# A change to a kernel

A Trainium2 kernel in raw Bass. Each change is traced through the code before it is run; then its result is given, and at the end why.

## The inputs

From the reference program:

~~~python
D_MODEL = 1024
BATCH = 1
SEQ = 512
DEPTH = 1
RWKV_HEAD_DIM = 64
RWKV_HEADS = D_MODEL // (2 * RWKV_HEAD_DIM)
RWKV_WIDTH = RWKV_HEADS * RWKV_HEAD_DIM
DECAY_LORA = 64
ICLR_LORA = 64
GATE_LORA = 128
GN_EPS = 64e-5
N_DIR = 2
DA_HEAD_DIM = 64
DA_HEADS = D_MODEL // (4 * DA_HEAD_DIM)
DA_V_DIM = 2 * DA_HEAD_DIM
DA_QK_WIDTH = DA_HEADS * 2 * DA_HEAD_DIM
DA_V_WIDTH = DA_HEADS * DA_V_DIM
SUBLN_EPS = 1e-5
Q_BLOCK = 128
ROPE_THETA = 500000.0
ROPE_DIM = DA_HEAD_DIM // 4
D_FF = 4 * D_MODEL
PLE_DIM = 256
N_BRANCH = 2
RMS_EPS = 1e-6
RWKV_COLS = 3 * RWKV_WIDTH + N_DIR * DECAY_LORA + N_DIR * ICLR_LORA + GATE_LORA
DA_COLS = 2 * DA_QK_WIDTH + DA_V_WIDTH
GATE_COLS = N_BRANCH * D_MODEL
IN_COLS = RWKV_COLS + DA_COLS + GATE_COLS
CTX_LEN = 256
GRID_W = 64
RET_HEADS = 4
RET_DK = 128
RET_DV = 128
RET_CHUNK = 128
RET_W = RET_HEADS * RET_DV
RET_SCALE = RET_DK ** -0.5
ATT_HEADS = 8
ATT_KV_HEADS = 2
ATT_GROUP = ATT_HEADS // ATT_KV_HEADS
ATT_HD = 64
EPS = 1e-6
def setup_inputs(seed=0):
    out = dict(first_inputs(seed))
    for name, value in second_inputs(seed + 1).items():
        if name != "x":
            out[name + "_2"] = value
    return out
def setup_inputs(seed=0):
    import zlib
    import numpy as np
    out = dict(_drawn_inputs(seed))
    spreads = {}
    factors = {'rwkv_w2': 8.0,
     'rwkv_a2': 7.043,
     'rwkv_k_k': 4.258,
     'rwkv_k_a': 3.56,
     'rwkv_ln_w': 4.355,
     'rwkv_ln_b': 8.0,
     'da_lk1': 5.232,
     'da_lq2': 5.833,
     'da_lk2': 8.0,
     'da_subln_w': 2.758,
     'norm_ple': 8.0,
     'c_ctx_2': 3.975,
     'norm1_g_2': 8.0,
     'norm2_g_2': 22.745,
     'ret_gn_g_2': 8.0,
     'q_norm_g_2': 8.0,
     'k_norm_g_2': 8.0,
     'final_norm_g_2': 7.596}
    for name, (base, spread) in spreads.items():
        noise = np.random.default_rng([zlib.crc32(name.encode()), seed]).standard_normal(out[name].shape)
        drawn = base * np.exp(spread * noise) if base else spread * noise
        out[name] = jnp.asarray(drawn.astype(out[name].dtype))
    for name, factor in factors.items():
        out[name] = (out[name] * factor).astype(out[name].dtype)
    return out
~~~

## The kernel

This version passes the check below. Parts that the changes do not touch are left out, as marked.

~~~python
from contextlib import ExitStack
import numpy as np
import concourse.bass as bass
from concourse import mybir
F32 = mybir.dt.float32
F32R = mybir.dt.float32r
ALU = mybir.AluOpType
ACT = mybir.ActivationFunctionType
AX_X = mybir.AxisListType.X
P = 128
D = 1024
T = 512
TC = 256
KT = D // P
# ... lines 15 to 21 left out
FF_GROUPS = 4
# ... lines 23 to 53 left out
def shape_constants():
# ... lines 55 to 67 left out
    before = [lambda row, col: row < col, lambda row, col: row > col]
# ... lines 69 to 71 left out
    for n in (1, 2, 4, 8, 16, 32):
        joined = (i[:, None] % 64 // (2 * n) == t64 // (2 * n)) & (i[:, None] % 64 // n != t64 // n)
# ... lines 74 to 90 left out
    row, col = (t // 64).astype(f), (t % 64).astype(f)
# ... lines 92 to 104 left out
STREAM = ([("w_da", n, 1, 8, True) for n in DA_ORDER] + [("w_rwkv", 12, 3, 8, True), ("w_rwkv", 0, 12, 8, True)]
# ... lines 106 to 118 left out
TILES = [(name, first + j, kt, split) for name, first, n, kt, split in STREAM for j in range(n)]
WEIGHTS = {name: (max(t for m, t, _, _ in TILES if m == name) + 1, kt) for name, _, kt, _ in TILES}
SBUF_END = 229344
RAW_SLOTS = 4
# ... lines 123 to 129 left out
class Job:
    def __init__(self, weight, moving, width=T, unit=None, bank=None):
        self.weight, self.moving, self.width, self.unit, self.bank = weight, moving, width, unit, bank
        self.key = weight if unit is None else (weight, unit)
        self.kt = TILES[weight][2] if unit is None else len(moving)
class Program:
    def __init__(self, nc, ctx, dram):
        self.nc, self.ctx, self.dram = nc, ctx, dram
        self.pair = [ctx.enter_context(nc.psum_tensor(f"pair{i}", [P, 1024], F32)) for i in range(4)]
        self.bank = [self.pair[i // 2][:, 512 * (i % 2):512 * (i % 2) + 512] for i in range(8)]
        raw_start = -(-(SBUF_END - nc.sbuf_bytes_remaining) // 32) * 32
        self.raw = self.tile("w_raw", [P, RAW_SLOTS, 1024])
        self.raw_low = nc.alloc_sbuf_tensor_at("w_raw_low", [P, RAW_SLOTS, 1024], F32R, offset=raw_start)
        self.raw_landed = [self.sem(f"raw_landed{i}") for i in range(RAW_SLOTS)]
        self.hi_made, self.lo_made = self.sem("w_hi_made"), self.sem("w_lo_made")
        self.job_done = self.sem("job_done")
        self.sum_squared, self.sum_added, self.sum_done, self.sum_log, self.sum_rstd, self.sum_hi, self.sum_lo = (
            self.sem("sum_" + k) for k in ("sq", "acc", "done", "log", "rstd", "hi", "lo"))
# ... lines 148 to 156 left out
        self.split_no = {}
        self.last_job = {}
    def sem(self, name):
        return self.ctx.enter_context(self.nc.semaphore(name))
# ... lines 161 to 165 left out
    def stage_sems_kept(self, prefix, names):
        return {k: self.sem(prefix + k) for k in names}
    def tile(self, name, shape, dtype=F32, ctx=None, side=None):
        return (ctx or self.ctx).enter_context(self.nc.sbuf_tensor(name, shape, dtype, side=side))
    def room(self, start, end):
        at = [self.room_start + int(1024 * start)]
        def tile(name, shape, dtype=F32):
            size = 4
            for n in shape[1:]:
                size *= n
            here = at[0]
            at[0] += -(-size // 32) * 32
            assert at[0] <= min(self.room_start + 1024 * end, SBUF_END), (name, at[0])
            return self.nc.alloc_sbuf_tensor_at(name, shape, dtype, offset=here)
        return tile
    def plan(self, jobs):
        self.first_job = self.jobs
        self.first_split = len(self.seq)
        for job in jobs:
            if job.key not in self.last_job:
# ... lines 186 to 188 left out
                if TILES[job.weight][3]:
# ... lines 190 to 196 left out
                    self.split_no[job.key] = len(self.seq)
# ... lines 198 to 200 left out
        n = 1 if key in self.units else 2
        before = [self.half_at[key] + i - 2 * SPLIT_SLOTS for i in range(n)]
        return max([self.last_job[self.half_user[h]] for h in before if h >= 0], default=0)
    def slot(self, key):
# ... lines 205 to 213 stand in the diff
            old = w - RAW_SLOTS
            if old >= 0 and TILES[old][3]:
                sp.wait_ge(self.lo_made, self.raw_free(old))
            elif old >= 0:
                sp.wait_ge(self.job_done, self.last_job[old])
            sp.dma_start(self.raw[:, w % RAW_SLOTS, 0:kt * P], self.dram[name][tile])\
                .then_inc(self.raw_landed[w % RAW_SLOTS], 16)
        self.streamed = max(self.streamed, min(until, len(TILES)))
    def landed(self, w):
        return self.raw_landed[w % RAW_SLOTS], 16 * (w // RAW_SLOTS + 1)
    def source(self, key):
# ... lines 225 to 229 left out
class Stage:
# ... lines 231 to 249 left out
    def late(self, n):
# ... lines 251 to 253 left out
def gemm_block(pr, hi, lo, stages, first_ahead=(), pe_after=nothing, act_after=nothing, dve_after=nothing, sp_after=nothing,
# ... lines 255 to 257 left out
    pr.plan([stage.jobs[n] for stage, n in order])
    first, first_split, splits, end = pr.first_job, pr.first_split, len(pr.seq) - pr.first_split, pr.taken
    behind()
    batches, at = [], 0
# ... lines 262 to 267 left out
    def bank(g):
        return job_of[g].bank if job_of[g].bank is not None else pr.bank[(first_bank + turns.index(g)) % BANKS]
# ... lines 270 to 277 left out
    with nc.Block() as block:
        @block.sync
        def _(sp):
# ... lines 281 to 288 left out
        def _(pe):
            pe_first(pe)
            for batch in batches:
# ... lines 292 to 300 left out
                for k, g in [(k, g) for i in range(len(pieces)) for g in batch for k in range(edges[i], edges[i + 1])]:
# ... lines 302 to 306 left out
                    slot, col = pr.slot(job.key)
# ... lines 308 to 319 left out
        def _(pool):
# ... lines 321 to 324 left out
        def _(act):
            split = split_before
            def cast():
                nonlocal split
                key = pr.seq[first_split + split]
                source, made = pr.source(key)
# ... lines 331 to 333 left out
                slot, col = pr.slot(key)
# ... lines 335 to 344 left out
        def _(dve):
            split = split_before
            def low():
                nonlocal split
                key = pr.seq[first_split + split]
                source, _ = pr.source(key)
                slot, col = pr.slot(key)
                cols = slice(col, col + source.shape[-1])
                dve.wait_ge(pr.hi_made, pr.split_no[key])
                nc.vector.tensor_tensor(lo[:, slot, cols], source, hi[:, slot, cols].bitcast(F32), ALU.subtract).then_inc(pr.lo_made, 1)
                split += 1
# ... lines 356 to 365 left out
class DiffAttention:
    def __init__(self, pr, Q, x, scratch, turned_room, out_hi, out_lo):
        self.pr, self.Q, self.out_hi, self.out_lo = pr, Q, out_hi, out_lo
# ... lines 369 to 372 left out
        self.probT, self.oT, self.small, self.lam = (
            scratch("da_" + k, shape) for k, shape in (("probT", [P, TB, T]), ("oT", [P, 4, T]), ("small", [P, 2, 8]), ("lam", [P, 8])))
# ... lines 375 to 379 left out
    def unit(self, slot):
# ... lines 381 to 388 left out
    def load(self, pool):
        nc, dram = self.pr.nc, self.pr.dram
# ... lines 391 to 403 left out
        pr, nc, s, Q = self.pr, self.pr.nc, self.s, self.Q
# ... lines 405 to 455 left out
        pr, nc, s = self.pr, self.pr.nc, self.s
# ... lines 457 to 498 left out
    def dve(self, dve, slot):
        pr, nc, s, Q, small = self.pr, self.pr.nc, self.s, self.Q, self.small
# ... lines 501 to 527 left out
        pr, nc, s = self.pr, self.pr.nc, self.s
# ... lines 529 to 554 left out
        self.pr, self.jobs, self.Q, self.beside, self.norm, self.x_in, self.consts_in, self.rstd = (
            pr, jobs, Q, beside, norm, x_in, consts_in, rstd)
# ... lines 557 to 610 left out
        self.pr, self.jobs, self.U, self.pad, self.beside, self.spill, self.rstd = pr, jobs, U, pad, beside, spill, rstd
        self.gates, self.activations = gates, activations
        self.scaled, self.own, self.added, self.zeroed = (pr.opening("shift_" + k) for k in ("scaled", "own", "added", "zeroed"))
# ... lines 614 to 618 left out
        pr, nc = self.pr, self.pr.nc
# ... lines 620 to 628 left out
    def add(self, dve, n):
        pr, nc, pad, t = self.pr, self.pr.nc, self.pad, RWKV_ORDER[n]
        U = self.U(t)
        dve.wait_ge(self.own, n + 1)
        nc.vector.scalar_tensor_tensor(U, pad[:, n % 2, 0:T], pr.param("mu_prev")(t), U, ALU.mult, ALU.add).then_inc(self.added, 1)
        dve.wait_ge(self.added, 2 * n + 1)
        nc.vector.scalar_tensor_tensor(U, pad[:, n % 2, 2:T + 2], pr.param("mu_next")(t), U, ALU.mult, ALU.add).then_inc(self.added, 1)
# ... lines 636 to 656 left out
    def __init__(self, pr, x, x_hi=None, x_lo=None, gain=None):
        self.pr, self.x, self.gain, self.x_hi, self.x_lo = pr, x, gain, x_hi, x_lo
        self.use, self.split = pr.sum_uses, pr.sum_splits
# ... lines 660 to 668 left out
        pr, nc, u = self.pr, self.pr.nc, self.use
# ... lines 670 to 681 left out
        pr = self.pr
# ... lines 683 to 685 left out
        one = pr.sum_sq[:, 0, :] if k == 1 else pr.sum_acc[:, :]
        pr.nc.vector.tensor_tensor(pr.sum_acc[:, :], one, pr.sum_sq[:, k % 2, :], ALU.add).then_inc(pr.sum_added, 1)
    def pool(self, pool):
        pr, nc, u = self.pr, self.pr.nc, self.use
# ... lines 690 to 701 left out
        pr, nc, u = self.pr, self.pr.nc, self.use
# ... lines 703 to 707 left out
        pr, nc, u = self.pr, self.pr.nc, self.use
# ... lines 709 to 711 left out
        pr, nc, u = self.pr, self.pr.nc, self.use
        act.wait_ge(pr.sum_done, u + 1)
        nc.scalar.activation(rstd, pr.bank[7], ACT.Ln, scale=1.0 / D, bias=pr.eps(0)).then_inc(pr.sum_log, 1)
    def finish_exp(self, act, rstd):
        pr, nc, u = self.pr, self.pr.nc, self.use
        act.wait_ge(pr.sum_log, u + 1)
        nc.scalar.activation(rstd, rstd, ACT.Exp, scale=-0.5).then_inc(pr.sum_rstd, 1)
# ... lines 719 to 728 left out
        self.pr, self.x, self.rstd, self.out_gain, self.first = pr, x, rstd, out_gain, first
# ... lines 730 to 732 left out
        self.squared, self.added, self.summed, self.log, self.made = (
            lambda n: (pr.sum_squared, KT * u + n), lambda n: (pr.sum_added, (KT - 2) * u + n), lambda n: (pr.sum_done, u + n),
            lambda n: (pr.sum_log, u + n), lambda n: (pr.sum_rstd, u + n))
# ... lines 736 to 743 left out
        pr, nc = self.pr, self.pr.nc
        k, half = self.steps[i]
# ... lines 746 to 757 left out
        pr, nc, cols = self.pr, self.pr.nc, self.cols(half)
# ... lines 759 to 763 left out
        pr, nc = self.pr, self.pr.nc
# ... lines 765 to 773 left out
        pr, nc, cols = self.pr, self.pr.nc, self.cols(half)
# ... lines 775 to 795 left out
        pr, nc, u = self.pr, self.pr.nc, self.use
# ... lines 797 to 799 left out
        x, hi, _ = self.parts(k)
        nc.scalar.activation(hi, x, ACT.Copy, scale=self.gain(k)).then_inc(pr.sum_hi, 1)
# ... lines 802 to 806 left out
        pr, nc = self.pr, self.pr.nc
# ... lines 808 to 817 left out
        self.pr, self.w, self.s = pr, pr.taken, len(pr.seq)
        cols, slot = slice(0, TILES[self.w][2] * P), pr.halves // 2 % SPLIT_SLOTS
        self.raw, self.hi, self.lo = pr.raw[:, self.w % RAW_SLOTS, cols], hi[:, slot, cols], lo[:, slot, cols]
    def high(self, act):
        act.wait_ge(*self.pr.landed(self.w))
        self.pr.nc.scalar.copy(self.hi, self.raw).then_inc(self.pr.hi_made, 1)
    def low(self, dve):
        dve.wait_ge(self.pr.hi_made, self.s + 1)
        self.pr.nc.vector.tensor_tensor(self.lo, self.raw, self.hi.bitcast(F32), ALU.subtract).then_inc(self.pr.lo_made, 1)
# ... lines 827 to 835 left out
        self.pr, self.first, self.parts, self.rstd, self.w_hi, self.staged, self.spill = pr, first, parts, rstd, w_hi, staged, spill
        self.hi_made, self.lo_made, self.out, self.stored = (pr.sem("gate_" + k) for k in ("hi", "lo", "out", "stored"))
# ... lines 838 to 848 left out
        at, pair = self.point_of[j] + 3, self.point_of[j] + 3 - self.start_of_pairs
# ... lines 850 to 858 left out
    def bank(self, j):
        return self.pr.bank[0 if j == 2 else 3]
    def pe(self, pe, point):
        pr, nc = self.pr, self.pr.nc
        for at in self.tiles[point]:
# ... lines 864 to 876 left out
    def high(self, act, j):
        pr = self.pr
        act.wait_ge(*pr.landed(self.first + j))
        if j >= 2:
            act.wait_ge(pr.job_done, pr.last_job[self.first + j - 2])
        pr.nc.scalar.copy(self.w_hi[:, j % 2, :], self.weight(j)).then_inc(self.hi_made, 1)
    def low(self, dve, j):
        dve.wait_ge(self.hi_made, j + 1)
        self.pr.nc.vector.tensor_tensor(self.weight_low(j), self.weight(j), self.w_hi[:, j % 2, :].bitcast(F32), ALU.subtract).then_inc(self.lo_made, 1)
    def act(self, act, point):
        pr = self.pr
# ... lines 888 to 891 left out
        pr = self.pr
# ... lines 893 to 938 left out
        both = lambda p: [(d, dirs[d][p % 2]) for d in range(2)]
# ... lines 940 to 1452 left out
                def added(p, d):
                    a = dirs[d][p % 2]
                    dve.wait_ge(s["li"], 4 * p + 2 * d + 1)
                    nc.vector.tensor_tensor(a["Lc"][:, :, :], a["Lc"][:, :, :], wide(c["ident64"]), ALU.add).then_inc(s["li"], 1)
# ... lines 1457 to 1590 left out
        self.pr, self.A, self.B, self.out_hi, self.out_lo = pr, A, B, out_hi, out_lo
# ... lines 1592 to 1596 left out
        self.small, self.qgain = room("at_small", [P, 4, 4]), spare[1]("at_qgain", [P, 1])
# ... lines 1598 to 1634 left out
        pr, nc, c, s = self.pr, self.pr.nc, self.pr.c, self.s
# ... lines 1636 to 1650 left out
        pr, nc, s = self.pr, self.pr.nc, self.s
# ... lines 1652 to 1664 left out
        pr, nc, s = self.pr, self.pr.nc, self.s
# ... lines 1666 to 1670 left out
        pr, nc, s = self.pr, self.pr.nc, self.s
# ... lines 1672 to 1694 left out
        pr, nc, s = self.pr, self.pr.nc, self.s
# ... lines 1696 to 1705 left out
        pr, nc, c, s = self.pr, self.pr.nc, self.pr.c, self.s
# ... lines 1707 to 1743 left out
        pr, nc, c, s = self.pr, self.pr.nc, self.pr.c, self.s
# ... lines 1745 to 1779 left out
        pr, nc, c, s = self.pr, self.pr.nc, self.pr.c, self.s
# ... lines 1781 to 1826 left out
        self.pr, self.V = pr, V
# ... lines 1828 to 1833 left out
        (self.rope_in, self.landed, self.rate, self.lg, self.cw_made, self.exp, self.made, self.sin, self.cos, self.roped, self.centring_made) = (
            pr.sem("decay_" + k) for k in ("rope_in", "in", "rate", "lg", "cw", "exp", "made", "sin", "cos", "roped", "centring"))
# ... lines 1836 to 1867 left out
        for half in range(2):
# ... lines 1869 to 1903 left out
        nc, both = self.pr.nc, self.strip[:, h % 2, 384:512]
# ... lines 1905 to 1908 left out
def second_attention(pr, V, W, A, B, a_hi, a_lo, o, sq, decays, low, high, room, spare):
# ... lines 1910 to 1912 left out
    if True:
# ... lines 1914 to 1918 left out
        S = t("scores", [P, 2, TB, T])
# ... lines 1920 to 1924 left out
        if True:
# ... lines 1926 to 1998 left out
            def act_work(act, cast):
# ... lines 2000 to 2026 left out
                for h in range(H):
                    j = h - 1
                    for d in range(2):
                        if h:
                            act.wait_ge(s["o"], h)
                        nc.scalar.activation(dq[:, d, :], steps[:, d, :], ACT.Exp,
                                             scale=sm[:, 5, 4 * d + h:4 * d + h + 1]).then_inc(s["e2"], 1)
# ... lines 2034 to 2140 left out
        self.pr, self.U, self.u_gate, self.g2, self.rstd, self.y_hi, self.y_lo = pr, U, u_gate, g2, rstd, y_hi, y_lo
# ... lines 2142 to 2208 left out
class MergeDa(Stage):
# ... lines 2210 to 2241 left out
    def late(self, n):
        return n >= 3
class MergeRwkv(Stage):
# ... lines 2245 to 2259 left out
    def low(self, dve, n):
        dve.wait_ge(self.hi, n + 1)
        self.pr.nc.vector.tensor_tensor(self.m_lo[:, n, :], self.G[:, 8 + n, :], self.m_hi[:, n, :].bitcast(F32), ALU.subtract)\
            .then_inc(self.lo, 1)
# ... lines 2264 to 2276 left out
    def late(self, n):
# ... lines 2278 to 2321 left out
class Modulation:
# ... lines 2323 to 2336 left out
    def load(self, pool):
        for i in range(MOD_PARTS * KT):
            if i >= MOD_SLOTS:
                pool.wait_ge(self.added, self.used(i - MOD_SLOTS))
            pool.dma_start(self.w[:, i % MOD_SLOTS, :], self.pr.dram["w_mod"][i]).then_inc(self.landed[i % MOD_SLOTS], 16)
    def add(self, dve, n):
        nc, total = self.pr.nc, len(self.steps)
        for j in range(min(total, total * n // self.spread), min(total, total * (n + 1) // self.spread)):
            part, k, row = self.steps[j]
            i = KT * part + k
            acc, w, c = self.acc[:, row, :], self.w[:, i % MOD_SLOTS, :], self.cc[:, row, k:k + 1]
            dve.wait_ge(self.landed[i % MOD_SLOTS], 16 * (i // MOD_SLOTS + 1))
            combo = self.combos.index((part, row))
            if k == 0:
                if part:
                    dve.wait_ge(self.transposed, combo if part > 1 else row + 1)
                nc.vector.tensor_scalar(acc, w, c, None, ALU.mult).then_inc(self.added, 1)
            else:
                dve.wait_ge(self.added, j - (1 if part < 2 else 0))
                nc.vector.scalar_tensor_tensor(acc, w, c, acc, ALU.mult, ALU.add).then_inc(self.added, 1)
            if k == KT - 1:
                dve.wait_ge(self.added, j + 1)
                if combo:
                    dve.wait_ge(self.summed, combo)
                nc.vector.transpose(self.turned[:, :], acc).then_inc(self.transposed, 1)
                dve.wait_ge(self.transposed, combo + 1)
                nc.vector.tensor_reduce(self.sums[:, combo, :], self.turned[:, :].rearrange("p (b i) -> p b i", i=32), AX_X, ALU.add)\
                    .then_inc(self.summed, 1)
    def begin(self, dve):
        self.pr.nc.vector.tensor_reduce(self.select[:, :], self.pr.c["ident"].rearrange("p (a j) -> p j a", j=32), AX_X, ALU.add)\
            .then_inc(self.made, 1)
    def reduce(self, pe, combo):
        pe.wait_ge(self.summed, combo + 1)
        pe.wait_ge(self.made, 1)
        part, row = self.combos[combo]
# ... lines 2372 to 2377 left out
    def finish(self, dve):
# ... lines 2379 to 2385 left out
        for i, (row, part, gain) in enumerate(((0, 1, "norm1"), (1, 1, "norm1"), (0, 4, "norm2"))):
            nc.vector.scalar_tensor_tensor(pr.gains[:, i, :], pr.mod[:, row, KT * part:KT * (part + 1)], 1.0,
# ... lines 2388 to 2390 left out
        nc.vector.tensor_tensor(pr.gains[:, 4, :], pr.param_cols("norm_final"), pr.param_cols("norm_final"), ALU.mult)\
            .then_inc(self.made, 1)
        dve.wait_ge(self.made, 8)
        nc.vector.tensor_scalar_add(pr.gains[:, 4, :], pr.gains[:, 4, :], RMS_EPS).then_inc(self.made, 1)
# ... lines 2395 to 2402 stand in the diff
        x_hi, x_lo = parts
        early, late = slice(0, TC), slice(TC, T)
        quarter = lambda k, cols: [(x_hi[:, k + i, cols], x_lo[:, k + i, cols]) for i in range(KT // 2)]
        self.moving = {"b11": quarter(0, early), "b21": quarter(KT // 2, early), "b22": quarter(KT // 2, late)}
# ... lines 2407 to 2414 stand in the diff
    def job(self, w, Q, i):
        pr = self.pr
        source, moving, bank = self.UNITS[i]
# ... lines 2418 to 2428 stand in the diff
        return Q // 4 + self.first
    def parts(self, Q):
        return (self.ff.relu, self.ff.sq)[Q % 2]
    def quarters(self, Q):
# ... lines 2433 to 2459 stand in the diff
            self.pr.nc.scalar.activation(part, part, ACT.Square).then_inc(self.squared, 1)
    def high(self, act, Q, t):
        ff, g = self.ff, self.group(Q)
        act.wait_ge(self.squared, 2 * Q + 1 + t)
        if g >= 2:
            act.wait_ge(self.pr.job_done, ff.first_done + ff.last_down[g - 2])
# ... lines 2466 to 2473 stand in the diff
            dve.wait_ge(self.copied, Q + 1)
            if Q == 0:
                dve.wait_ge(ff.sq_made, KT * self.first)
            else:
# ... lines 2478 to 2489 stand in the diff
            nc.vector.tensor_tensor(c[:, 1:3, :], both, c[:, 1:3, :], ALU.add).then_inc(self.joined, 1)
    def low(self, dve, Q, t):
        ff, g = self.ff, self.group(Q)
# ... lines 2493 to 2521 stand in the diff
    def __init__(self, pr, name, x, moving, f_hi, f_lo, relu, sq, norm, gate=None, modulation=None, mod_from=None, of=None, beside=None):
        self.beside, self.early = beside, nothing
        self.pr, self.x, self.f_hi, self.f_lo, self.relu, self.sq = pr, x, f_hi, f_lo, relu, sq
        self.norm, self.gate, self.modulation, self.mod_from, self.of = norm, gate, modulation, mod_from, of
        self.relu_made, self.sq_made, self.hi, self.lo, self.added = (pr.sem(f"{name}_{k}") for k in ("relu", "sq", "hi", "lo", "added"))
        order = self.order = [(kind, g, j, half) for i, (kind, g) in enumerate(ff_order()) for j in range(8)
                              for half in ((0, 1) if i == 0 and j < self.halved else (None,))
                              if not (self.paired and kind == "up" and g >= self.paired.first)]
# ... lines 2530 to 2535 left out
        weights = [(kind, g, j) for kind, g in ff_order() for j in range(8)]
# ... lines 2537 to 2545 left out
        self.last_down = {g: max(n for n, (k, gg, _, _) in enumerate(order) if k == "down" and gg == g) for g in range(FF_GROUPS)}
        self.due = []
        if modulation is not None:
            for part, row in modulation.combos:
                step = modulation.steps.index((part, KT - 1, row))
                n = min(m for m in range(len(order)) if len(modulation.steps) * (m + 1) // modulation.spread > step)
                self.due.append(n + 4)
    def cols(self, half):
        return slice(0, T) if half is None else slice(TC * half, TC * half + TC)
    def before(self, pe, n):
        kind, g, j, i = self.order[n]
        if kind == "pair":
            self.paired.before(pe, self.paired.number(g, j), i)
        if kind == "down" and j == 0:
            pe.wait_ge(self.lo, 8 * (g + 1))
        if n == 1 and self.of is not None:
            self.of.pe(pe)
# ... lines 2563 to 2570 left out
    def act(self, act, n, bank, done):
        nc = self.pr.nc
        kind, g, j, half = self.order[n]
# ... lines 2574 to 2596 left out
    def dve(self, dve, n, bank, done):
        nc, x = self.pr.nc, self.x
        kind, g, j, half = self.order[n]
# ... lines 2600 to 2645 left out
    def low(self, dve, u, g, j):
        dve.wait_ge(self.hi, u + 1)
        self.pr.nc.vector.tensor_tensor(self.f_lo[:, g % 2, j, :], self.sq[:, u % 2, :], self.f_hi[:, g % 2, j, :].bitcast(F32), ALU.subtract)\
            .then_inc(self.lo, 1)
# ... lines 2650 to 2703 left out
class Ple(Stage):
# ... lines 2705 to 2793 left out
    def late(self, n):
        return n % 2 == 1 and n > 1
class SecondIn(Stage):
    FIRST = 3
# ... lines 2798 to 2831 left out
    def act(self, act, n, bank, done):
# ... lines 2833 to 2838 left out
        for k in {1: range(0, 2), 2: range(2, 4), 3: range(4, KT)}.get(n, ()):
            act.wait_ge(self.y_made, k + 1)
            nc.scalar.activation(self.a_hi[:, k, :], self.y[:, k % 4, :], ACT.Identity, bias=pr.mod[:, 0, k:k + 1]).then_inc(self.hi, 1)
        k = n - self.SQUARES
        if 0 <= k < KT:
# ... lines 2844 to 2847 left out
            nc.scalar.activation(pr.sum_sq[:, k % 2, :], self.x[:, k, :], ACT.Square).then_inc(self.sq, 1)
        if n == self.FACTOR:
            act.wait_ge(self.rms, 1)
            nc.scalar.activation(self.factor[:, 1, :], pr.bank[6], ACT.Ln, scale=1.0 / D, bias=pr.eps(0)).then_inc(self.rms_log, 1)
            act.wait_ge(self.rms_log, 1)
            nc.scalar.activation(self.factor[:, 1, :], self.factor[:, 1, :], ACT.Exp, scale=-0.5).then_inc(self.rms_made, 1)
# ... lines 2854 to 2857 left out
        nc.scalar.activation(dest, bank[:, 0:dest.shape[-1]], ACT.Copy, scale=self.scales(tile)).then_inc(self.out, 1)
    def dve(self, dve, n, bank, done):
        pr, nc = self.pr, self.pr.nc
        if n == 0:
            dve.wait_ge(self.made, 1)
            for k in range(KT + 1):
# ... lines 2864 to 2868 left out
                if k:
                    dve.wait_ge(self.hi, k)
                    nc.vector.scalar_tensor_tensor(self.a_lo[:, k - 1, :], self.y[:, (k - 1) % 4, :], pr.mod[:, 0, k - 1:k],
                                                   self.a_hi[:, k - 1, :].bitcast(F32), ALU.add, ALU.subtract).then_inc(self.lo, 1)
        k = n - self.SQUARES
        if 1 <= k < KT:
# ... lines 2875 to 2877 left out
            one = pr.sum_sq[:, 0, :] if k == 1 else pr.sum_acc[:, :]
            nc.vector.tensor_tensor(pr.sum_acc[:, :], one, pr.sum_sq[:, k % 2, :], ALU.add).then_inc(self.sq_added, 1)
# ... lines 2880 to 2887 left out
class SecondUp(FeedForward):
    RAW = 3
# ... lines 2890 to 2893 left out
    def __init__(self, pr, name, x, x_hi, x_lo, y, before_sum, shifted, differences, shift_step, paired, *args, **kwargs):
        self.halved = self.RAW
        self.differences, self.shift_step = differences, shift_step
        (self.turned_raw, self.turned_shift, self.turned_high, self.turned_low) = (
            pr.sem(f"{name}_turned_{k}") for k in ("raw", "shift", "hi", "lo"))
        self.turned_hi, self.turned_lo, sums, copy = paired
# ... lines 2900 to 2906 stand in the diff
            pr.sem(f"{name}_{k}") for k in ("y", "y_hi", "y_lo", "half", "shift", "shift_in"))
        for n in range(2 * self.RAW):
            half, width = self.order[n][3], TC + (2 if n % 2 == 0 else 0)
            self.jobs[n] = Job(self.jobs[n].weight, [(before_sum.x_hi[:, k, half, 0:width], before_sum.x_lo[:, k, half, 0:width])
                                                     for k in range(KT)], width)
    def turned_at(self, n):
# ... lines 2913 to 2936 stand in the diff
    def turned_dve(self, dve, t):
        nc, shift, hi = self.pr.nc, self.turned_shifts(t), self.turned_hi[t][:, :, :].bitcast(F32)
        made = (0, 1, 5, 9)[t]
        if shift is None:
            dve.wait_ge(self.turned_high, made + 1)
# ... lines 2942 to 2948 stand in the diff
                                           ALU.add, ALU.subtract).then_inc(self.turned_low, 1)
    def batches(self):
        first = 2 * self.RAW
# ... lines 2952 to 2971 left out
    def act(self, act, n, bank, done):
# ... lines 2973 to 2983 left out
        if n in self.SQUARED:
# ... lines 2985 to 2987 left out
            nc.scalar.activation(self.relu[:, u % 2, :], self.relu[:, u % 2, :], ACT.Relu, bias=self.shifted[:, u:u + 1]).then_inc(self.shift_in, 1)
# ... lines 2989 to 2992 left out
    def dve(self, dve, n, bank, done):
# ... lines 2994 to 2996 left out
        for k in self.SCALED.get(n, ()) + ((KT,) if n == 4 else ()):
# ... lines 2998 to 3000 left out
            if k:
                dve.wait_ge(self.y_hi, k)
                nc.vector.scalar_tensor_tensor(self.x_lo[:, k - 1, :], self.y[(k - 1) // 4][:, (k - 1) % 4, :], pr.mod[:, 0, 23 + k:24 + k],
# ... lines 3004 to 3010 stand in the diff
            at = self.turned_at(n)
            if at is not None and at >= self.TURNED:
                self.turned_dve(dve, at - self.TURNED)
            super().dve(dve, n, bank, done)
# ... lines 3015 to 3022 left out
        if half == 0:
            nc.vector.tensor_copy(self.shifted[:, u:u + 1], bank[:, TC:TC + 1]).then_inc(self.shift_out, 1)
# ... lines 3025 to 3028 left out
def bass_two_blocks(nc, dram, out):
    with ExitStack() as ctx:
        pr = Program(nc, ctx, dram)
        stored = pr.sem("out_stored")
# ... lines 3033 to 3044 left out
        pr.mod = pr.tile("mod", [P, 2, 48])
# ... lines 3046 to 3051 left out
        pr.sum_sq, pair = pr.tile("norm_sq", [P, 2, T]), pr.tile("norm_pair", [P, 2, T])
# ... lines 3053 to 3065 left out
        with ExitStack() as in_scope:
# ... lines 3067 to 3124 left out
            def landed(sp):
                sp.wait_ge(spilled, 48)
                sp.wait_ge(lora_in, 16)
# ... lines 3128 to 3165 left out
        f_hi, f_lo = room("ff1_f_hi", [P, 2, KT, T], F32R), room("ff1_f_lo", [P, 2, KT, T], F32R)
# ... lines 3167 to 3203 left out
        out2 = SecondOut(pr, "out2", x, split_parts(a_hi, a_lo, KT), norm2, gate=lambda n: pr.mod[:, 0, 16 + n:17 + n],
# ... lines 3205 to 3207 left out
        relu, sq = room("ff2_relu", [P, 2, T]), room("ff2_sq", [P, 2, T])
        f_hi, f_lo = room("ff2_f_hi", [P, 2, KT, T], F32R), room("ff2_f_lo", [P, 2, KT, T], F32R)
        half = KT // 2
        turned_y = [pr.room(at, at + 8)(f"ff2_y{i}", [P, half, T]) for i, at in enumerate((129, 154))]
# ... lines 3212 to 3222 stand in the diff
            for k in range(KT):
                norm_out.scale(dve, k, 1)
        def store(sp):
            for half in range(2):
# ... lines 3227 to 3280 left out
def kernel(**inputs):
# ... lines 3282 to 3285 left out
    dram = {k: nc.dram_tensor(f"in_{k}", v.shape, F32, kind="ExternalInput").ap() for k, v in arrays.items()}
# ... lines 3287 to 3290 left out
~~~

## The check

Each version is built for the chip and then run in the instruction-level simulator with its race detector on. The run must end, and the outputs must be finite and agree with the reference within bounds. A version can fail by a data race, a semaphore race, a deadlock, NaN or inf, wrong values, a read of memory that it has not written, or a refusal by the build. The simulator fills memory that was never written with NaN and refuses most reads of bytes that still belong to an earlier tile.

## Change 1, to the kernel above

~~~diff
--- before.py
+++ after.py
@@ -205,9 +205,10 @@
         at = self.half_at[key] % (2 * SPLIT_SLOTS)
         return at // 2, 512 * (at % 2)
     def raw_free(self, w):
-        if (w, 5) in self.split_no:
-            return self.split_no[w, 5]
-        return self.split_no[(w - 1, 6) if (w - 1, 6) in self.split_no else w]
+        if (w, PairedUps.LAST_OF_FIRST) in self.split_no:
+            return self.split_no[w, PairedUps.LAST_OF_FIRST]
+        last = (w - 1, PairedUps.LAST_OF_SECOND)
+        return self.split_no[last if last in self.split_no else w]
     def stream(self, sp, until):
         for w in range(self.streamed, min(until, len(TILES))):
             name, tile, kt, split = TILES[w]
@@ -2395,8 +2396,9 @@
     def ready(self, engine):
         engine.wait_ge(self.made, 9)
 class PairedUps:
-    UNITS = (("a11", "b11", "y0"), ("s2", "t2", "x1"), ("a12", "b21", "x0"), ("s3", "t3", "w0"), ("s1", "t1", "y1"), ("s4", "b22", "z0"), ("a22", "t4", "z1"))
-    FIRST, JOIN, NEXT, SPREAD, LAST = 0, 2, 3, 4, 6
+    UNITS = (("s1", "t1", "y"), ("a11", "b11", "w0"), ("a12", "b21", "x0"), ("s2", "t2", "x1"), ("s3", "t3", "w1"), ("a22", "t4", "z1"), ("s4", "b22", "z0"))
+    COPY, JOIN, SPREAD, LAST = 1, 3, 4, 6
+    LAST_OF_FIRST, LAST_OF_SECOND = 2, 5
     def __init__(self, pr, name, first, parts, turned_hi, turned_lo, sums, copy, turned_ready):
         self.first = first
         self.pr, self.sums, self.copy, self.turned_ready = pr, sums, copy, turned_ready
@@ -2407,8 +2409,8 @@
         for t in range(4):
             self.moving[f"t{t + 1}"] = [(turned_hi[t][:, i, :], turned_lo[t][:, i, :]) for i in range(KT // 2)]
         self.pairs = []
-        self.summed, self.copied, self.joined, self.positive, self.squared = (
-            pr.sem(f"{name}_{k}") for k in ("w_sum", "copied", "joined", "positive", "squared"))
+        self.chain, self.third = ([pr.sem(f"{name}_{k}{i}") for i in range(2)] for k in ("w_chain", "w_third"))
+        self.copied, self.joined, self.positive, self.squared = (pr.sem(f"{name}_{k}") for k in ("copied", "joined", "positive", "squared"))
     def bank(self, name):
         col = TC * int(name[1])
         return self.pr.bank[4 + "wxyz".index(name[0])][:, col:col + TC]
@@ -2418,11 +2420,13 @@
         if i == 0:
             self.pairs.append(w)
         first, second = pr.raw[:, w % RAW_SLOTS, :], pr.raw[:, (w + 1) % RAW_SLOTS, :]
+        added = lambda n: (self.chain[Q % 2], 16 * (4 * (Q // 2) + n))
+        total = self.sums[Q % 2]
         raw = {"a11": (first[:, 0:512], pr.landed(w)), "a12": (first[:, 512:1024], pr.landed(w)), "a22": (second[:, 512:1024], pr.landed(w + 1)),
-               "s1": (self.sums[0], (self.summed, 4 * Q + 1)), "s2": (self.sums[1], (self.summed, 4 * Q + 2)),
-               "s3": (second[:, 0:512], (self.summed, 4 * Q + 3)), "s4": (self.sums[2], (self.summed, 4 * Q + 4))}
+               "s1": (total, added(2)), "s2": (total, added(3)), "s4": (total, added(4)),
+               "s3": (second[:, 0:512], (self.third[Q % 2], 16 * (Q // 2 + 1)))}
         pr.units[w, i] = raw[source]
-        return Job(w, self.moving[moving], TC, unit=i, bank=self.bank(bank))
+        return Job(w, self.moving[moving], TC, unit=i, bank=self.bank(f"y{Q % 2}" if bank == "y" else bank))
     def number(self, g, q):
         return 4 * (g - self.first) + q
     def group(self, Q):
@@ -2433,27 +2437,29 @@
         return self.parts(Q).rearrange("p a (b t) -> p (a b) t", b=2)
     def before(self, pe, Q, i):
         bank = self.UNITS[i][2]
-        if bank == "y1":
+        if bank == "w1":
             pe.wait_ge(self.copied, Q + 1)
-        elif Q and bank in ("w0", "x1", "y0", "z0"):
-            pe.wait_ge(self.joined, 4 * (Q - 1) + {"w0": 2, "x1": 1, "y0": 3, "z0": 4}[bank])
+        elif bank == "y" and Q > 1:
+            pe.wait_ge(self.joined, 4 * (Q - 2) + 3)
+        elif bank in ("w0", "x0", "z1") and Q:
+            pe.wait_ge(self.joined, 4 * (Q - 1) + {"w0": 2, "x0": 1, "z1": 4}[bank])
         if Q == 0 and self.UNITS[i][1] in self.turned_ready:
             pe.wait_ge(*self.turned_ready[self.UNITS[i][1]])
     def act(self, act, Q, i, bank, done):
-        if i == self.FIRST:
+        if i == self.COPY:
             if Q:
                 act.wait_ge(self.joined, 4 * (Q - 1) + 1)
             act.wait_ge(self.pr.job_done, done)
             self.pr.nc.scalar.copy(self.copy, bank).then_inc(self.copied, 1)
-        if i == 1 and Q % 4:
+        if i == 2 and Q % 4:
             self.positives(act, Q - 1)
-        if i in (3, 4) and Q % 4:
-            self.high(act, Q - 1, i - 3)
+        if i in (4, 5) and Q % 4:
+            self.high(act, Q - 1, i - 4)
     def positives(self, act, Q):
         act.wait_ge(self.joined, 4 * Q + 4)
         for t in range(2):
             part = self.parts(Q)[:, t, :]
-            self.pr.nc.scalar.activation(part, part, ACT.Relu).then_inc(self.positive, 1)
+            self.pr.nc.scalar.activation(part, part, ACT.Relu, scale=(1.0, -1.0)[t]).then_inc(self.positive, 1)
         for t in range(2):
             part = self.parts(Q)[:, t, :]
             act.wait_ge(self.positive, 2 * Q + 1 + t)
@@ -2466,8 +2472,8 @@
         self.pr.nc.scalar.copy(ff.f_hi[:, g % 2, 2 * (Q % 4) + t, :], self.parts(Q)[:, t, :]).then_inc(ff.hi, 1)
     def dve(self, dve, Q, i, bank, done):
         nc, ff = self.pr.nc, self.ff
-        if i in (4, 5) and Q % 4:
-            self.low(dve, Q - 1, i - 4)
+        if i in (5, 6) and Q % 4:
+            self.low(dve, Q - 1, i - 5)
         dve.wait_ge(self.pr.job_done, done)
         c = self.quarters(Q)
         if i == self.JOIN:
@@ -2478,12 +2484,12 @@
                 dve.wait_ge(ff.lo, KT * self.first + 2 * (Q - 1))
             both = self.pr.bank[5].rearrange("p (b t) -> p b t", b=2)
             nc.vector.tensor_tensor(c[:, 0:2, :], both, self.copy.unsqueeze(1).to_broadcast([P, 2, TC]), ALU.add).then_inc(self.joined, 1)
-        if i == self.NEXT:
+        if i == self.SPREAD:
             dve.wait_ge(self.joined, 4 * Q + 1)
             nc.vector.tensor_tensor(c[:, 2, :], bank, c[:, 1, :], ALU.add).then_inc(self.joined, 1)
-        if i == self.SPREAD:
             dve.wait_ge(self.joined, 4 * Q + 2)
-            nc.vector.tensor_tensor(c[:, 1:4:2, :], bank.unsqueeze(1).to_broadcast([P, 2, TC]), c[:, 1:3, :], ALU.add).then_inc(self.joined, 1)
+            fifth = self.bank(f"y{Q % 2}")
+            nc.vector.tensor_tensor(c[:, 1:4:2, :], fifth.unsqueeze(1).to_broadcast([P, 2, TC]), c[:, 1:3, :], ALU.add).then_inc(self.joined, 1)
         if i == self.LAST:
             dve.wait_ge(self.joined, 4 * Q + 3)
             both = self.pr.bank[7].rearrange("p (b t) -> p b t", b=2)
@@ -2493,29 +2499,43 @@
         dve.wait_ge(ff.hi, KT * self.first + 2 * Q + t + 1)
         self.pr.nc.vector.tensor_tensor(ff.f_lo[:, g % 2, 2 * (Q % 4) + t, :], self.parts(Q)[:, t, :],
                                         ff.f_hi[:, g % 2, 2 * (Q % 4) + t, :].bitcast(F32), ALU.subtract).then_inc(ff.lo, 1)
-    def weights(self, pool, Q):
-        pr, nc, w = self.pr, self.pr.nc, self.pairs[Q]
-        s1, s2, s4 = self.sums
-        first, second = pr.raw[:, w % RAW_SLOTS, :], pr.raw[:, (w + 1) % RAW_SLOTS, :]
-        a11, a12, a21, a22 = first[:, 0:512], first[:, 512:1024], second[:, 0:512], second[:, 512:1024]
-        source = [source for source, _, _ in self.UNITS]
-        def split(name):
-            if Q:
-                pool.wait_ge(pr.lo_made, pr.split_no[self.pairs[Q - 1], source.index(name)])
-        pool.wait_ge(*pr.landed(w))
-        pool.wait_ge(*pr.landed(w + 1))
-        split("s1")
-        nc.gpsimd.tensor_tensor(s1, a21, a22, ALU.add).then_inc(self.summed, 1)
-        pool.wait_ge(self.summed, 4 * Q + 1)
-        split("s2")
-        nc.gpsimd.tensor_tensor(s2, s1, a11, ALU.subtract).then_inc(self.summed, 1)
-        nc.gpsimd.tensor_tensor(a21, a11, a21, ALU.subtract).then_inc(self.summed, 1)
-        pool.wait_ge(self.summed, 4 * Q + 2)
-        split("s4")
-        nc.gpsimd.tensor_tensor(s4, a12, s2, ALU.subtract).then_inc(self.summed, 1)
+    def quarter(self, Q, name):
+        w = self.pairs[Q] + int(name[1]) - 1
+        matrix, tile, _, _ = TILES[w]
+        at = 512 * (int(name[2]) - 1)
+        return self.pr.dram[matrix][tile][:, at:at + 512]
+    def split(self, pool, Q, name):
+        if Q >= 0:
+            source = [source for source, _, _ in self.UNITS].index(name)
+            pool.wait_ge(self.pr.lo_made, self.pr.split_no[self.pairs[Q], source])
+    def begin(self, pool, Q):
+        if Q < 2:
+            pool.wait_ge(self.pr.sum_added, (KT - 2) * (self.norm_before.use + 1))
+            pool.wait_ge(self.pr.sum_done, self.norm_before.use + 1)
+        self.split(pool, Q - 2, "s4")
+        pool.dma_start(self.sums[Q % 2], self.quarter(Q, "a21")).then_inc(self.chain[Q % 2], 16)
+    def add(self, pool, Q, n, name):
+        pool.wait_ge(self.chain[Q % 2], 16 * (4 * (Q // 2) + n))
+        pool.dma_start(self.sums[Q % 2], self.quarter(Q, name), accum_op=ALU.add).then_inc(self.chain[Q % 2], 16)
+    def third_sum(self, pool, Q):
+        w = self.pairs[Q] + 1
+        pool.wait_ge(*self.pr.landed(w))
+        pool.dma_start(self.pr.raw[:, w % RAW_SLOTS, 0:512], self.quarter(Q, "a11"), accum_op=ALU.add).then_inc(self.third[Q % 2], 16)
     def pool(self, pool):
         for Q in range(len(self.pairs)):
-            self.weights(pool, Q)
+            if Q % 4 == 0:
+                self.begin(pool, Q)
+                self.add(pool, Q, 1, "a22")
+                self.third_sum(pool, Q)
+            self.split(pool, Q, "s1")
+            self.add(pool, Q, 2, "a11")
+            if Q % 4 < 3:
+                self.begin(pool, Q + 1)
+            self.split(pool, Q, "s2")
+            self.add(pool, Q, 3, "a12")
+            if Q % 4 < 3:
+                self.add(pool, Q + 1, 1, "a22")
+                self.third_sum(pool, Q + 1)
 class FeedForward(Stage):
     halved = 0
     paired = None
@@ -2900,7 +2920,7 @@
         low = lambda n: (self.turned_low, n)
         self.paired = PairedUps(pr, name, 2, (x_hi, x_lo), self.turned_hi, self.turned_lo, sums, copy,
                                 {"t1": low(1), "t2": low(5), "t3": low(9), "t4": low(10)})
-        self.paired.ff = self
+        self.paired.ff, self.paired.norm_before = self, before_sum
         super().__init__(pr, name, x, split_parts(x_hi, x_lo, KT), *args, **kwargs)
         self.x_hi, self.x_lo, self.y, self.sum_before, self.shifted = x_hi, x_lo, y, before_sum, shifted
         self.y_made, self.y_hi, self.y_lo, self.half_out, self.shift_out, self.shift_in = (
@@ -2913,24 +2933,28 @@
         kind, g, j, _ = self.order[n]
         return j if (kind, g) == ("down", self.paired.first - 2) and j < self.TURNED + 4 else None
     def difference(self, dve, t):
-        nc, y, d, h = self.pr.nc, self.y, self.differences, KT // 2
+        nc, y, d = self.pr.nc, self.y, self.differences
         early, late = slice(0, TC), slice(TC, T)
-        one, other = ((y[0][:, :, late], y[0][:, :, early]), (y[1][:, :, late], d[0][:, :, :]), (y[1][:, :, late], y[0][:, :, late]),
-                      (y[1][:, :, early], d[1][:, :, :]))[t]
         if t in (1, 3):
             dve.wait_ge(self.turned_raw, t)
         if t == 0:
             dve.wait_ge(self.y_made, KT)
-        nc.vector.tensor_tensor(d[t][:, :, :], one, other, ALU.subtract).then_inc(self.turned_raw, 1)
+        if t in (0, 2):
+            one, other = ((y[0][:, :, early], y[0][:, :, late]), (y[1][:, :, late], y[0][:, :, late]))[t // 2]
+            nc.vector.tensor_tensor(d[t][:, :, :], one, other, ALU.subtract).then_inc(self.turned_raw, 1)
+        else:
+            other = y[1][:, :, late if t == 1 else early]
+            nc.vector.scalar_tensor_tensor(d[t][:, :, :], d[t - 1 if t == 1 else 1][:, :, :], -1.0, other, ALU.mult, ALU.subtract)\
+                .then_inc(self.turned_raw, 1)
     def turned_shifts(self, t):
-        return {1: self.pr.mod[:, 0, 28:32], 2: self.shift_step}.get(t)
+        return {1: self.shift_step[:, 4:8], 2: self.shift_step[:, 0:4]}.get(t)
     def turned_act(self, act, t):
         nc, shift = self.pr.nc, self.turned_shifts(t)
         act.wait_ge(self.turned_raw, 4)
         if shift is None:
             nc.scalar.copy(self.turned_hi[t][:, :, :], self.differences[t][:, :, :]).then_inc(self.turned_high, 1)
             return
-        act.wait_ge(self.turned_shift, 1)
+        act.wait_ge(self.turned_shift, 2)
         for i in range(KT // 2):
             nc.scalar.activation(self.turned_hi[t][:, i, :], self.differences[t][:, i, :], ACT.Identity, bias=shift[:, i:i + 1])\
                 .then_inc(self.turned_high, 1)
@@ -2942,7 +2966,7 @@
             nc.vector.tensor_tensor(self.turned_lo[t][:, :, :], self.differences[t][:, :, :], hi, ALU.subtract)\
                 .then_inc(self.turned_low, 1)
             return
-        dve.wait_ge(self.turned_shift, 1)
+        dve.wait_ge(self.turned_shift, 2)
         for i in range(KT // 2):
             dve.wait_ge(self.turned_high, made + i + 1)
             nc.vector.scalar_tensor_tensor(self.turned_lo[t][:, i, :], self.differences[t][:, i, :], shift[:, i:i + 1], hi[:, i, :],
@@ -3004,7 +3028,8 @@
                                                self.x_hi[:, k - 1, :].bitcast(F32), ALU.add, ALU.subtract).then_inc(self.y_lo, 1)
         if n == 0:
             half = pr.mod[:, 0, 24:32]
-            nc.vector.tensor_tensor(self.shift_step, half[:, 4:8], half[:, 0:4], ALU.subtract).then_inc(self.turned_shift, 1)
+            nc.vector.tensor_tensor(self.shift_step[:, 0:4], half[:, 4:8], half[:, 0:4], ALU.subtract).then_inc(self.turned_shift, 1)
+            nc.vector.tensor_scalar(self.shift_step[:, 4:8], half[:, 4:8], -1.0, None, ALU.mult).then_inc(self.turned_shift, 1)
         if n >= 2 * self.RAW:
             if n in self.LOW:
                 self.low(dve, self.LOW[n], 0, self.LOW[n])
@@ -3212,11 +3237,11 @@
         turned_hi = [pr.room(at, at + 4)(f"ff2_turned_hi{t}", [P, half, TC], F32R) for t, at in enumerate((129, 133, 154, 158))]
         differences, turned_lo = ([pr.room(137 + 4 * t, 141 + 4 * t)(f"ff2_{k}{t}", [P, half, TC], dtype) for t in range(4)]
                                   for k, dtype in (("difference", F32), ("turned_lo", F32R)))
-        sums = (pr.sum_sq[:, 0, :], pr.sum_sq[:, 1, :], pr.room(162, 164)("ff2_w_sum", [P, T])[:, :])
-        small = pr.room(153.25, 154)("ff2_shift", [P, SecondUp.RAW + 4 + 1])
+        sums = (pr.sum_sq[:, 0, :], pr.sum_sq[:, 1, :])
+        small = pr.room(153.25, 154)("ff2_shift", [P, SecondUp.RAW + 8 + 1])
         copy = pr.room(0, 16)("ff2_copy", [P, KT, T])[:, 0, TC:T]
         ff2 = SecondUp(pr, "ff2", x, a_hi, a_lo, turned_y, norm2, small[:, 0:SecondUp.RAW], differences,
-                       small[:, SecondUp.RAW:SecondUp.RAW + 4], (turned_hi, turned_lo, sums, copy), f_hi, f_lo,
+                       small[:, SecondUp.RAW:SecondUp.RAW + 8], (turned_hi, turned_lo, sums, copy), f_hi, f_lo,
                        relu, sq, norm_out, gate=lambda n: pr.mod[:, 0, 40 + n:41 + n])
         pr.taken = out2.jobs[0].weight
         def last_scale(dve):
~~~

### Trace

1. Hunks in order.
 - `raw_free`: unit numbers 5 and 6 become `LAST_OF_FIRST` = 2 and `LAST_OF_SECOND` = 5.
 - `UNITS`: new order. s1 goes to bank 6 at half `Q % 2`, w0/w1 to bank 4, x0/x1 to bank 5, z1/z0 to bank 7.
 - Semaphores: `summed` goes; `chain` and `third` come, two of each.
 - `job`: sources and waits. `before`: PE bank waits. `act`/`dve`: step numbers, Relu scale, the two joins at step 4.
 - Pool: GpSimd arithmetic becomes accumulating DMAs into `sums[Q % 2]` and raw.
 - `difference`, `turned_shifts`, `shift_step`: signs, 8 columns, `turned_shift` to 2. `sums` has two tiles.

2. `raw_free`. Tile w holds a11 and a12, units 1 and 2, so the last is 2. Tile w+1 holds s3's bytes `second[:, 0:512]` (unit 4) and a22 (unit 5), so the last is 5. For the second tile the key is `(w - 1, 5)`, and w-1 is the pair's key. Both constants match.

3. Do the additions give the right product? New s1 = a21+a22, s2 = s1+a11, s4 = s2+a12, s3 = a21+a11. Take the second output row negated, A' = (a11, a12; -a21, -a22). The old formulas on A' give S1' = -s1, S2' = -s2, S3' = s3, S4' = a12-S2' = s4. So t1, t2 and t4 must flip, while t3 and b22 stay.
 - d0 = b11-b12, the old b12-b11 flipped.
 - d1 = -d0-b22 = -(b22-(b12-b11)), flipped.
 - d2 = b22-b12, unchanged.
 - d3 = -d1-b21 = T2-b21; old was b21-T2, flipped.
 The negated row is t = 1, and `scale=(1.0, -1.0)[t]` restores it before Relu.

4. Shifts. d1 misses -m1: `shift_step[:, 4:8]` = -half[4:8]. d2 misses m1-m0: columns 0:4. d0 and d3 cancel. Two increments are made and both readers wait for 2. `small` is 3+8+1 = 12 floats, 48 bytes, inside 0.75 KiB. d1 waits `turned_raw` 1 and d3 waits 3, when d1 exists.

5. Joins for Q=0. Copy w0 at step 1. At step 3, c0 = x0+copy and c1 = x1+copy, joined 1. At step 4, c2 = w1+c1, joined 2; wait 2; c1 and c3 = y+{c1, c2}, joined 3. At step 6, c1 += z0 and c2 += z1, joined 4. The y product is unit 0, earlier on PE than unit 4 whose `done` DVE waits for; matmuls complete in program order. Each VectorE join takes one PSUM tensor and SBUF for the other.

6. Chain for even Q. Q=0: begin brings 16; add(1) waits 16, making 32 = `added(2)`. `split(s1)`, then add(2) waits 32, making 48 = s2. `split(s2)`, then add(3) waits 48, making 64 = s4. Q=2: begin waits for the low split of s4 of Q=0, then 80, 96, 112, 128; `added(2)` is 16*(4+2) = 96. Q=6: 16*12 = 192 before begin, ends at 256. Could a later increment meet an earlier wait? Every later add follows the `lo_made` of the reader, which follows its `hi_made`. Only one DMA is in flight per chain semaphore, as the Trainium skill's DMA page asks for accumulates on the same bytes. GpSimd issue is the permitted accumulating path.

7. Third sum. `pool.wait_ge(*pr.landed(w))` covers the plain load, then a11 from DRAM is accumulated into columns 0:512. s3 waits 16*(Q//2+1): Q=0 16, Q=2 32, Q=7 64. Its successor on the same semaphore comes after begin(Q+2), behind s4's split. Other readers of those bytes: none, since a21 for the chain comes from DRAM. Raw is overwritten only after a22's low split, later than s3's.

8. Deadlock? At Q=0, pool reaches begin(1) after the low split of s1(0). add(1,1) and third_sum(1) come after s2(0), and third_sum(1) needs a raw tile in one of the other two slots; four slots hold both pairs. For Q=2, third_sum needs pair 0's a22 split; it is issued in trip Q=1 after s2(1), by which time a22(0) is split. Trip 3 begins nothing; trip 4 begins behind s4(2). Progress holds.

9. First use of `sum_sq`. `begin` for Q<2 waits `sum_added` 6*(use+1) and `sum_done` use+1, covering the earlier norm's GpSimd readers and its PE sum. For Q≥2 the s4 split closes it.

10. PSUM. w1 waits `copied`; w0(Q) waits 4(Q-1)+2, after w1's read. x0(Q) waits +1. z1(Q) waits +4, and z0 follows it on PE. y(Q) waits only 4(Q-2)+3. Halves y0 and y1 are columns 0:256 and 256:512 of bank 6, one 2 KiB bank, and the PSUM page says different columns of one bank still collide. Does PE writing y1 for Q=1 meet VectorE reading y0 at step 4 of Q=0? PE first finishes a22(0) and s4(0), then needs the s1(1) low split, a VectorE instruction. If that split is queued behind step 4's joins, `lo_made` orders the read before the write. The s1(1) split stands three jobs after step 4; the lines that set VectorE's lookahead are left out.

11. Activations. `positives(Q-1)` at step 2 waits joined 4(Q-1)+4, made at the previous step 6. High at 4, 5 and low at 5, 6 keep order. JOIN at Q=2 waits lo 16+2 = 18, made by low(Q=0) at steps 5 and 6 of Q=1. t1 is now the first moving operand, and `low(1)` guards it.

12. Weighing. Signs, counts, shifts and DMA orders close. The riskiest access is the PE write to bank 6 beside VectorE's read of its other half. Its candidate ordering is PE's dependence on the s1 low split, issued in order on VectorE, plus two whole PE jobs in between; a lookahead of more than three jobs would leave a bank race. The forecast is a pass, with that conflict as the main alternative.

Verdict before the run: it passes the check (chance of passing: 64 in 100).

### Result

The version failed with a data race.

~~~text
PsumBankConflict: PSUM bank conflict (core 0): PE WRITE(pair3) and the earlier DVE READ(pair3) both use PSUM bank 6, partitions 0-31, and nothing orders them: the earlier instruction is DVE instruction #1422 and engine PE is only synchronized with DVE instructions through #1417.
Prior Instruction I-17896 : DVE TensorTensor wait:S[ff2_joined]>=2 out=[dt.float32@ff2_relu_12652_set+256:[[1024, 128], [512, 2], [1, 256]]] in=[dt.float32@pair3_set:[[1024, 128], [0, 2], [1, 256]], dt.float32@ff2_relu_12652_set+256:[[1024, 128], [1, 512]]] op=AluOpType.add  update:S[ff2_joined]++1
Current Instruction I-14668 :  PE Matmult wait:S[w_lo_made]>=193 out=[dt.float32@pair3_set+256:[[1024, 128], [1, 256]]] in=[dt.float32r@ff2_turned_hi0_12658_set:[[1024, 128], [1, 256]], dt.float32r@w_hi1_2008_set+2560:[[3072, 128], [1, 128]]] start_tensor_calc=True stop_tensor_calc=False tile_size=(128, 128) tile_position=(0, 0) 
~~~

## Trying a fix

Step 10 found this fault: the prior DVE read of `pair3_set` is Q=0's third join, and the PE write at `pair3_set+256` is s1(1), waiting only for `w_lo_made` 193. PE is synchronized through #1417, short of #1422. The repair must order every y(Q) after join 4(Q-1)+3.

~~~diff
--- before.py
+++ after.py
@@ -2440,6 +2440,6 @@
         if bank == "w1":
             pe.wait_ge(self.copied, Q + 1)
-        elif bank == "y" and Q > 1:
-            pe.wait_ge(self.joined, 4 * (Q - 2) + 3)
+        elif bank == "y" and Q:
+            pe.wait_ge(self.joined, 4 * (Q - 1) + 3)
         elif bank in ("w0", "x0", "z1") and Q:
             pe.wait_ge(self.joined, 4 * (Q - 1) + {"w0": 2, "x0": 1, "z1": 4}[bank])
~~~

For Q=1 the new wait is `joined` 3, exactly the increment on the reported read, and later pairs follow alike. It covers the older same-half read too. That join needs only unit 4, earlier on PE than y(Q), so no cycle is expected. Banks 4, 5 and 7 already wait for their last readers. The remaining risk is a later DMA, raw-slot or value fault that this early stop hid; a pass is likely. Chance of passing: 83 in 100.

The patched version passed the check.

The patched version passed: the bank conflict is gone and nothing it hid showed, though it was not run on a chip. The patch cures the fault, but gives up the overlap of y(Q) with the previous pair's third join, so alternating halves allows nothing that a single half would not: one half would need the same wait. Keeping that overlap needs a second bank. "That join needs only unit 4" is false: it also reads unit 0 and waits for `joined` `4 * Q + 2`. Both rest on products earlier on PE and on ACT's copy of w0, and the run ended without a deadlock.

## Why change 1 failed

Different columns of one PSUM bank still collide; the message and the Trainium skill's PSUM page both give this rule. Before the change `before` kept it: y0 waited for `joined` `4 * (Q - 1) + 3`, after the y1 read, and y1 for `copied`. The page measured a TensorE write beside a VectorE read at disjoint columns as an error with wrong reads, so a chip would be harmed whenever the two overlap.

The trace in hindsight. Step 10 found the pair and the bank rule, then rested the ordering on a condition: "If that split is queued behind step 4's joins, `lo_made` orders the read before the write." The queue place was never shown. Step 12 rightly named too long a lookahead as the danger, though the lines that would fix its limit of three jobs are left out, but forecast a pass and added "two whole PE jobs in between", which is time on PE and orders nothing on DVE.

The message settles the queue place. The matmul itself waits for `w_lo_made` 193, yet PE is synchronized with DVE only through #1417, so the split that makes 193 is at or before #1417 and ahead of the join, #1422. A count shows why the slots permit this. The row of `w_hi1` is 3072 elements, likely three slots of 1024, so six halves. Unit 7, s1 of Q=1, then needs only unit 1 of Q=0 finished, so its split may precede the join at unit 4.

To carry over. When a product moves to the other half of a PSUM bank to be double-buffered, find the semaphore wait that puts each PE write after the other engines' earlier reads of either half in the same 32-partition quadrants. A weight split that runs ahead on the reader's engine is such a wait only if it is shown to be issued after that read.
